# A change to a kernel

A Trainium2 kernel in raw Bass. Each change is traced through the code before it is run; then its result is given, and at the end why.

## The inputs

From the reference program:

~~~python
D_MODEL = 1024
BATCH = 1
SEQ = 512
DEPTH = 2
N_MIXERS = 2
EPS = 1e-6
POOL_WINDOWS = (2, 4, 8, 16)
N_POOL_GROUPS = len(POOL_WINDOWS)
POOL_GROUP_DIM = D_MODEL // N_POOL_GROUPS
HEAD_DIM = 64
N_HEADS = D_MODEL // HEAD_DIM
D_ATTN = N_HEADS * HEAD_DIM
ATTN_PATTERNS = ((128, 1), (512, 4), (2048, 16))
N_ATTN_GROUPS = len(ATTN_PATTERNS)
HEAD_GROUPS = tuple(N_HEADS // N_ATTN_GROUPS + (1 if g < N_HEADS % N_ATTN_GROUPS else 0) for g in range(N_ATTN_GROUPS))
ROPE_THETA = 10000.0
D_FF = -(-8 * D_MODEL // (3 * 256)) * 256
N_POOL_LAYERS = (DEPTH + 1) // 2
N_ATTN_LAYERS = DEPTH // 2
NEG_INF = -1e30
MIX_WIDTH = D_MODEL
SGU_CHUNK = 128
SGU_WIDTH = MIX_WIDTH // 2
SGU_GROUPS = 4
SGU_GROUP_DIM = SGU_WIDTH // SGU_GROUPS
ATT_WIDTH = MIX_WIDTH - SGU_WIDTH
ATT_HEAD_DIM = 64
ATT_HEADS = ATT_WIDTH // ATT_HEAD_DIM
IDX_HEADS = 4
IDX_HEAD_DIM = 64
TOPK_MAX = 256
ROPE_THETA_2 = 500000.0
ROPE_FRACTION = 4
D_FF_2 = 2816
Q_BLOCK = 128
RMS_EPS = 1e-6
def setup_inputs(seed=0):
    out = dict(first_inputs(seed))
    for name, value in second_inputs(seed + 1).items():
        if name != "x":
            out[name + "_2"] = value
    return out
def setup_inputs(seed=0):
    import zlib
    import numpy as np
    out = dict(_drawn_inputs(seed))
    spreads = {}
    factors = {'ada_b_2': 3.999,
     'norm_ffn1_2': 8.0,
     'norm_mix_2': 6.584,
     'sgu_b_2': 8.0,
     'norm_ffn2_2': 8.0,
     'final_norm_2': 2.73}
    for name, (base, spread) in spreads.items():
        noise = np.random.default_rng([zlib.crc32(name.encode()), seed]).standard_normal(out[name].shape)
        drawn = base * np.exp(spread * noise) if base else spread * noise
        out[name] = __import__('jax').numpy.asarray(drawn.astype(out[name].dtype))
    for name, factor in factors.items():
        out[name] = (out[name] * factor).astype(out[name].dtype)
    return out
~~~

## The kernel

This version passes the check below. Parts that the changes do not touch are left out, as marked.

~~~python
from contextlib import ExitStack
import numpy as np
import concourse.bass as bass
from concourse import mybir
P = 128
S = 512
D = 1024
KC = D // P
NB = S // P
DFF = 2816
NF = DFF // P
HD = 64
# ... lines 13 to 27 left out
HEAD_GROUPS = ((0, 6), (6, 11), (11, 16))
TOPK = 128
SGU_GROUPS = 4
IDX_HEADS = 4
N_MOD = 9
# ... lines 33 to 39 stand in the diff
OFF_U, OFF_VA, OFF_Q, OFF_K, OFF_V, OFF_IQ, OFF_IK, OFF_IW = 0, 512, 1024, 1536, 2048, 2560, 2816, 2880
VEC_ROWS = {}
_at = 0
for _name, _n in (("norm_mix", 16), ("norm_ffn", 16), ("norm_final", 8), ("pool_scale", 8), ("c", 8),
                  ("f1", 16), ("mix2", 16), ("f2", 16), ("final2", 8)):
# ... lines 45 to 81 left out
def two_pi_parts():
    left, parts = 2.0 * np.pi, []
    for bits in (9, 9, 9):
# ... lines 85 to 87 left out
        parts.append(float(c))
        left -= c
    parts.append(float(np.float32(left)))
    return parts
def program(nc, x, norm_mix, norm_ffn, norm_final, pool_w_in, pool_w_group, pool_scale, pool_w_out,
# ... lines 93 to 95 left out
    with ExitStack() as ctx:
# ... lines 97 to 126 left out
        mod = place("mod", [P, 2 * N_MOD * KC])
        coefs = place("coefs", [P, 2, 5, KC])
# ... lines 129 to 134 left out
        shift_sums = place("shift_sums", [P, 2, 2, 4])
# ... lines 136 to 220 left out
        s_used = sem("slab_used_by_pe")
        s_x = sem("x_chunk_ready")
# ... lines 223 to 237 left out
        s_adastep = sem("ada_partial_sum")
# ... lines 239 to 241 left out
        s_mod = sem("modulation_ready")
# ... lines 243 to 331 left out
        N0, R0 = {}, {}
        for name, n in [("pool_in", 8), ("group", 2), ("pool_out", 8), ("ffn0", 66), ("proj0", 24), ("out0", 8),
                        ("ffn1", 66), ("ffn2", 66), ("proj1", 23), ("out1", 8), ("ffn3", 66), ("ffn4", 66),
# ... lines 335 to 360 left out
        H0 = {name: 8 * i for i, name in enumerate(
            ["n0", "n1", "n2", "attn0", "n3", "n5", "n6", "attn1", "n7", "n8", "n9", "attn2", "n10"])}
        KEPT = [{1: "n3", 2: "n5", 3: "n7", 4: "n8", 5: "n10"}[f] for f in BLOCKED]
        HT0 = {name: 8 * i for i, name in enumerate(["n3", "n5", "n6", "n7", "n8", "n9", "n10"])}
# ... lines 365 to 398 left out
        LAST_STEP = {h: s for s, (h, _, _) in enumerate(A0)}
# ... lines 400 to 404 left out
        ATT = [dict(nh=16, u0=0, h0=0, nu=len(A0), b=a1), dict(nh=8, u0=len(A0), h0=16 - len(O_VECTOR), p0=16, nu=32, b=a2),
               dict(nh=8, u0=len(A0) + 32, h0=24 - len(O_VECTOR), p0=48, nu=32, b=a2)]
# ... lines 407 to 438 left out
        for u in range(32):
            RING.append(("probs", u))
            if u in (11, 19, 27):
                RING.append(("coefs", u // 8 - 1))
        RING_AT = {entry: i for i, entry in enumerate(RING)}
# ... lines 444 to 453 left out
        def _(sp):
# ... lines 455 to 473 left out
            def load_list(name, srcs, c):
                for j, src in enumerate(srcs):
                    load(R0[name] + j, src, shape=c)
            def load_ffn(f):
                nb = R0[f"ffn{f}"]
                g, u = kview(gate_of[f]), kview(up_of[f])
                if f in BLOCKED:
                    for j, w in enumerate((g, g, u, u)):
# ... lines 482 to 491 left out
                    for j, src in enumerate(down_slabs(down_of[f])):
                        load(nb + 44 + j, src, shape=512)
                    return
                with sp.Fori(0, NF // 2) as i:
                    for j, w in enumerate((g, g, u, u)):
                        half = j % 2
                        load(nb + j, w[:, 4 * half:4 * half + 4, bass.ds(i * 256, 256)], i, shape=256)
                for j, src in enumerate(down_slabs(down_of[f])):
# ... lines 500 to 504 left out
            for j, src in enumerate(by_pair[7:8] + by_pair[4:6] + by_pair[2:4] + by_pair[0:2]):
# ... lines 506 to 513 left out
            for layer in range(2):
# ... lines 515 to 518 left out
                for j, src in enumerate(pairs_of(w, OFF_IQ, 1)):
# ... lines 520 to 530 left out
                for j, src in enumerate(rest):
# ... lines 532 to 542 left out
        def _(pool):
            def ada_loads(u0, u1):
                def halves(u, i=0):
                    w = kview(ada_w_2[u // ADA_UNITS])
                    for half in range(2):
                        if u:
# ... lines 549 to 554 stand in the diff
            def mix_tables(m):
                pool.wait_ge(s_used, N0[f"proj{m}"])
                if m == 0:
                    pool.wait_ge(s_adastep, 8 * ADA_DOWN[1][0][0])
                    pool.dma_start(a1["cos"][:], rope_c.rearrange("p (n s) -> p n s", s=S)).then_inc(s_phaseld, 16)
# ... lines 560 to 564 left out
                pool.dma_start(a2["causal"][:], masks_c[3]).then_inc(s_phaseld, 16)
                pool.dma_start(a2["masks"][:, 0, 0:P], masks_c[3, :, 0:P]).then_inc(s_phaseld, 16)
                pool.dma_start(a2["sguw"][:], sgu_w_2[l].rearrange("g t s -> t g s")).then_inc(s_phaseld, 16)
                pool.dma_start(a2["bbc"][:].rearrange("p g t -> p (g t)"),
                               sgu_b_2[l].rearrange("g t -> (g t)")[None, :].to_broadcast([P, 4 * P]))\
# ... lines 570 to 577 stand in the diff
                pool.wait_ge(s_actT, AT0[f"proj{m}"] + i + 1)
                if i >= 2:
                    pool.wait_ge(s_rot, RO0[m] + i - 1)
                for h in (0, HD):
                    for to, src in ((h, h + rows), (h + rows, h)):
# ... lines 583 to 597 left out
            ada_loads(0, ADA_DOWN[1][0][0])
# ... lines 599 to 601 left out
            for f in (1, 2):
                pool.wait_ge(s_used, N0[f"ffn{f}"] + 74)
                ada_loads(ADA_DOWN[f][0][0], ADA_DOWN[f + 1][0][0])
            positions(1)
            mix_tables(1)
            for i in range(11):
                swap_halves(1, i)
            for j in range(*POOL_LO):
# ... lines 610 to 616 stand in the diff
                swap_halves(2, i)
            for j in range(*POOL_LO):
                project_lo(2, j)
            pool.wait_ge(s_alo, ACT0[5] + NF)
            pool.dma_start(final_gain, final_norm_2[None, :].to_broadcast([P, D])).then_inc(s_gain, 16)
        PHASE_LD = [64, 64 + 64, 64 + 128]
        @block.scalar
        def _(act):
            steps = [0]
            def link(ins):
                steps[0] += 1
                ins.then_inc(s_act, 1)
                act.wait_ge(s_act, steps[0])
            def split_hi(nb, i=0):
# ... lines 631 to 637 left out
                if nb >= SPL:
                    act.wait_ge(s_used, nb - SPL + 1 + 4 * i)
                nc.scalar.activation(w_hi[:, nb % SPL, :], raw_slab(nb), ACT.Copy).then_inc(s_hi, 1)
            def square_chunk(q, k):
                if q == 5:
                    total, part, size = work[:, 0, :], work[:, 1 + (k - 1) % 2, :], gain_col("norm_final", k)
                else:
                    act.wait_ge(s_x, 8 * q + k + 1)
                    total, part, size = sumsq[:], sq[:, (k - 1) % 2, :], 1.0
# ... lines 647 to 652 left out
                else:
                    if k >= 3:
                        act.wait_ge(s_sum, sum_count(q, k - 2))
                    nc.scalar.activation(part, xT[:, k, :], ACT.Square, scale=size).then_inc(s_sq, 1)
# ... lines 657 to 659 left out
            def gained_hi(q, k):
                act.wait_ge(s_x, 8 * q + k + 1)
# ... lines 662 to 668 left out
            def token_squares(b):
                act.wait_ge(s_xin[1], 16 * NB)
                link(nc.scalar.activation(row_squares[:, b, :], x_nat[:, b, :], ACT.Square, scale=D ** -0.5, accum_out=sd4[:, 3, b:b + 1]))
# ... lines 672 to 677 left out
            def norm_tail(q, hname, shift):
# ... lines 679 to 687 left out
                base = H0[hname]
                for k in range(KC):
                    act.wait_ge(s_htmp, HT0[hname] + k + 1)
                    src = h_f[:, k, :] if hname in KEPT else work[:, k % 4, :]
                    if shift is None:
# ... lines 693 to 699 stand in the diff
                for k in ks:
                    square_chunk(q, k)
                    if q == 4:
                        square_chunk(5, k)
                    if q in SCALED_AFTER:
                        gained_hi(q, k)
            def act_his(f, kk):
# ... lines 707 to 710 left out
                else:
                    for c in (2 * kk, 2 * kk + 1):
                        act.wait_ge(s_used, m + (1, 2, 4, 5)[(c - 6) // 4] + 1)
                for c in (2 * kk, 2 * kk + 1):
                    nc.scalar.activation(act_hi[:, c, :], act_f[:, c, :], ACT.Copy).then_inc(s_ahi, 1)
            def blocked_ffn(f):
                n, r, o = N0[f"ffn{f}"], R0[f"ffn{f}"], order(f)
                shift = {1: None, 2: 0, 3: 48, 4: 72, 5: 120}[f]
                l, which = (shift // 72, shift % 72 // 48) if shift is not None else (0, 0)
                def product_hi(p, j, i):
# ... lines 721 to 728 left out
                    if p == 0 and j < 3 and isinstance(i, int) and i == 0:
                        if j == 2:
                            act.wait_ge(s_used, n + 4)
                    else:
                        act.wait_ge(s_used, m - SLOT_BACK[j] + 1 + 14 * i)
                    nc.scalar.activation(product_slab(f, j)[0], src, ACT.Copy).then_inc(s_hi, 1)
                def sum_hi(x):
# ... lines 736 to 739 left out
                    for k in range(4):
                        if shift is None:
                            nc.scalar.activation(s_tile[:, x, 0, k, :], sum_f[:, x, k, :], ACT.Copy).then_inc(s_shi, 1)
                            continue
                        add = shift_sums[:, l, which, k:k + 1] if x == 0 else mod[:, shift + 4 + k:shift + 5 + k]
                        nc.scalar.activation(s_tile[:, x, 0, k, :], sum_f[:, x, k, :], ACT.Identity, bias=add).then_inc(s_shi, 1)
                def body(p, i, last=False):
                    m, e, muls = n + 4 + 7 * p, 30 * o + 3 * p, 22 * o + 2 * (p + 1)
                    one = bank[(1 + p) % 2]
                    act.wait_ge(s_used, m + 1 + 14 * i)
# ... lines 750 to 754 left out
                    act.wait_ge(s_used, m + 2 + 14 * i)
# ... lines 756 to 758 left out
                    act.wait_ge(s_used, m + 3 + 14 * i)
# ... lines 760 to 772 left out
                    act.wait_ge(s_used, m + 7 + 14 * i)
# ... lines 774 to 782 left out
                for c in range(2):
                    act.wait_ge(s_used, n + 2)
# ... lines 785 to 794 left out
            def ffn(f, q_next):
                nb, at, dt, aa = N0[f"ffn{f}"], AT0[f"ffn{f}"], DT0[f"ffn{f}"], ACT0[f]
                def body(i, first=False):
# ... lines 798 to 801 left out
                    for c in range(2):
# ... lines 803 to 805 left out
                        else:
                            act.wait_ge(s_used, nb + 2 + 4 * i)
# ... lines 808 to 862 left out
            def project(m, groups, bufs):
# ... lines 864 to 872 left out
                def staged_tiles(g, tiles):
                    for c, (kind, idx) in enumerate(tiles):
                        act.wait_ge(s_used, n + slabs)
# ... lines 876 to 893 left out
                for g, (slabs, tiles) in enumerate(groups + [(0, [])]):
# ... lines 895 to 926 left out
                    if rotary:
                        staged += len(tiles)
                        turned = tiles
                        continue
                    if m == 0 and tiles:
                        for _, idx in tiles:
                            act.wait_ge(s_used, n)
# ... lines 934 to 938 left out
                    for kind, idx in turning:
                        if m == 0:
# ... lines 941 to 943 left out
                            continue
# ... lines 945 to 953 left out
                    if m == 0:
                        continue
                    for kind, idx in tiles:
                        act.wait_ge(s_used, n)
                        src = bank[2 * (g % 2) + idx % 2][:]
                        if kind == "u":
                            nc.scalar.activation(bufs["uT"][:, idx, :], src, ACT.Gelu).then_inc(s_actT, 1)
                            continue
# ... lines 962 to 965 left out
            def mix(m):
                t = ATT[m]
                u0, b_, nu, nh = t["u0"], a2, t["nu"], t["nh"]
                out = N0[f"out{m}"]
                def probs_hi(u):
                    n = (u // 8 + 1) * P
                    act.wait_ge(s_tr, u0 + u + 1)
# ... lines 973 to 994 left out
                for u in range(nu):
                    n = (u // 8 + 1) * P
                    act.wait_ge(s_masked, u0 + u + 1)
                    if u >= 2:
                        act.wait_ge(s_tr, u0 + u - 1)
# ... lines 1000 to 1088 left out
            link(nc.scalar.activation(vec[:], bank[5][:, 0:N_VEC], ACT.Copy))
# ... lines 1090 to 1098 left out
            link(nc.scalar.activation(adab[:], bank[5][:, P:P + 2 * N_MOD * KC], ACT.Copy))
            split_hi(nb + 3)
            nc.scalar.activation(cact[:], vec[:, VEC_ROWS["c"]:VEC_ROWS["c"] + KC], ACT.Silu).then_inc(s_vec, 1)
            for j in range(4):
                if j < 3:
                    split_hi(nb + 4 + 2 * j)
                for n, c in enumerate((6 - 2 * j, 7 - 2 * j)):
# ... lines 1106 to 1110 left out
            for j in range(2):
                split_hi(nb + j + 2)
                for c in range(4 - 4 * j, 8 - 4 * j):
                    act.wait_ge(s_used, nb + j + 1)
# ... lines 1115 to 1157 left out
        def _(dve):
            steps = [0]
            V = nc.vector
            def link(ins):
                steps[0] += 1
                ins.then_inc(s_dve, 1)
                dve.wait_ge(s_dve, steps[0])
# ... lines 1165 to 1170 left out
            def add_square(q, k):
# ... lines 1172 to 1176 left out
                if q == 5:
                    total, part = work[:, 0, :], work[:, 1 + (k - 1) % 2, :]
                else:
                    total, part = sumsq[:], sq[:, (k - 1) % 2, :]
                V.tensor_tensor(total, total, part, ALU.add).then_inc(s_sum, 1)
                if q == 4:
                    add_square(5, k)
            def rstd_columns(q):
                inv = sd4[:, 1, :]
                if q == 5:
                    first = sd4[:, 3, :]
                    dve.wait_ge(s_mean, nth(q) - 1)
                    link(V.tensor_scalar(first, bank[7][:, 0:NB], EPS, None, ALU.add))
                    link(V.reciprocal(inv, first))
                    V.tensor_tensor(first, bank[7][:, NB:2 * NB], inv, ALU.mult).then_inc(s_ratio, 1)
                    dve.wait_ge(s_sd, nth(q))
                    link(V.reciprocal(inv, sd4[:, 0, :]))
# ... lines 1194 to 1204 left out
            def norm_tail(q, hname, gains, shift, ahead):
# ... lines 1206 to 1212 left out
                for k in range(KC + 1):
# ... lines 1214 to 1218 left out
                    if k:
                        c = k - 1
                        dve.wait_ge(s_hhi, base + c + 1)
                        sh = 0.0 if shift is None else mod[:, shift + c:shift + c + 1]
                        V.scalar_tensor_tensor(out=h_lo[:, c, :], in0=normed(c), scalar=sh,
                                               in1=h_hi[:, c, :].bitcast(F32), op0=ALU.add, op1=ALU.subtract)\
                            .then_inc(s_hlo, 1)
            def residual(c, src, gate):
                V.scalar_tensor_tensor(out=xT[:, c, :], in0=src, scalar=1.0 if gate is None else gate[:, c:c + 1],
                                       in1=xT[:, c, :], op0=ALU.mult, op1=ALU.add).then_inc(s_x, 1)
# ... lines 1229 to 1232 left out
            def blocked_ffn(f):
                n, r, o = N0[f"ffn{f}"], R0[f"ffn{f}"], order(f)
                shift = {1: None, 2: 0, 3: 48, 4: 72, 5: 120}[f]
                l, which = (shift // 72, shift % 72 // 48) if shift is not None else (0, 0)
# ... lines 1237 to 1262 left out
                def sum_lo(x):
# ... lines 1264 to 1267 left out
                    for k in range(4):
                        dve.wait_ge(s_shi, 10 * o + 4 * x + k + 1)
                        if shift is None:
                            add = 0.0
                        else:
                            add = shift_sums[:, l, which, k:k + 1] if x == 0 else mod[:, shift + 4 + k:shift + 5 + k]
                        V.scalar_tensor_tensor(out=s_tile[:, x, 1, k, :], in0=sum_f[:, x, k, :], scalar=add,
                                               in1=s_tile[:, x, 0, k, :].bitcast(F32), op0=ALU.add, op1=ALU.subtract).then_inc(s_slo, 1)
                def body(p, i, last=False):
# ... lines 1277 to 1279 left out
                    def add(at, src, j, copied):
                        dve.wait_ge(s_evac, e + copied + 6 * i)
                        dve.wait_ge(s_used, m + j + 1 + 14 * i)
                        V.tensor_tensor(work[:, at, :], work[:, at, :], src[:], ALU.add).then_inc(s_comb, 1)
# ... lines 1284 to 1295 left out
                    add(0, bank[3], 3, 1)
                    product_lo(p, 6, i)
                    add(1, one, 4, 2)
# ... lines 1299 to 1304 left out
                    add(2, bank[2], 5, 3)
# ... lines 1306 to 1318 left out
                V.tensor_tensor(sum_f[:, 0], block(0, 256), block(4, 256), ALU.add).then_inc(s_ssum, 1)
# ... lines 1320 to 1331 left out
                for c in range(2):
                    dve.wait_ge(s_sil, 22 * o + c + 1)
                    dve.wait_ge(s_used, n + 4)
# ... lines 1335 to 1344 left out
            def ada_half(done, half, i=0):
                dve.wait_ge(s_adaload[half], 16 * (done + 1) + 16 * i)
                for j in range(4):
                    k = 4 * half + j
                    if k:
                        dve.wait_ge(s_adastep, 8 * done + k + 8 * i)
# ... lines 1351 to 1353 left out
                    else:
                        ins = V.scalar_tensor_tensor(out=ada_acc[:], in0=w, scalar=cact[:, k:k + 1], in1=ada_acc[:],
                                                     op0=ALU.mult, op1=ALU.add)
                    ins.then_inc(s_adastep, 1)
            def ada_sum(done, turned, i=0):
                dve.wait_ge(s_adastep, 8 * done + 8 + 8 * i)
                V.transpose(turned, ada_acc[:]).then_inc(s_adaturn, 1)
                dve.wait_ge(s_adaturn, done + 1 + i)
                V.tensor_reduce(ada_cols[:], turned.rearrange("p (b r) -> p b r", r=32), AX_X, ALU.add).then_inc(s_adacols, 1)
            def ada_out(done, src, i=0):
                dve.wait_ge(s_adamm, done + 1 + i)
                for r in range(4):
                    rows = slice(32 * r, 32 * r + 32)
                    ins = V.tensor_tensor(mod[rows, bass.ds(i * 4 + 4 * done, 4)],
                                          src[rows, 0:S // 32].rearrange("p (j r) -> p r j", r=4)[:, r, :],
                                          adab[rows, bass.ds(i * 4 + 4 * done, 4)], ALU.add)
                ins.then_inc(s_mod, 1)
            def ffn(f, q_next, gate):
                nb, at, dt, aa = N0[f"ffn{f}"], AT0[f"ffn{f}"], DT0[f"ffn{f}"], ACT0[f]
                def ada_in_down(s):
                    for u, start, after in ADA_DOWN.get(f, ()):
                        if s == after:
                            ada_out(u, bank[0 if after < 11 else 4])
                    for u, start, after in ADA_DOWN.get(f, ()):
# ... lines 1378 to 1382 left out
                def body(i, ada, first=False):
# ... lines 1384 to 1393 left out
                    if f < 2:
                        for c in range(2):
                            dve.wait_ge(s_used, nb + 2 + 4 * i)
# ... lines 1397 to 1405 left out
                    if f < 2:
                        for c in range(2):
                            dve.wait_ge(s_used, nb + 4 + 4 * i)
                            V.tensor_tensor(work[:, 2 + c, :], bank[2 + c][:], rstd_all[:], ALU.mult).then_inc(s_up, 1)
                    for c in range(2):
# ... lines 1411 to 1414 left out
                        else:
                            dve.wait_ge(s_used, nb + 4 + 4 * i)
# ... lines 1417 to 1420 left out
                                        act_hi[:, bass.ds(i * 2 + c, 1), :].bitcast(F32), ALU.subtract).then_inc(s_alo, 1)
                if f in BLOCKED:
                    blocked_ffn(f)
                    nb += 30
                else:
                    body(0, False, True)
# ... lines 1427 to 1433 stand in the diff
                    else:
                        dve.wait_ge(s_used, nb + 44 + 11 * (half + 1))
                for s in range(22):
                    if f in BLOCKED and s + 3 < NF // 2:
                        act_los(f, s + 3)
                    if s < (21 if q_next is None or q_next in SCALED_AFTER else 20):
                        split_lo(nb + 44 + s + 2)
                    if f == 2 and 7 <= s < 11:
                        dve.wait_ge(s_wide, 2)
                        for k in (2 * s - 14, 2 * s - 13):
                            V.scalar_tensor_tensor(out=xT[:, k, :], in0=xT[:, k, :], scalar=gain("norm_final")[:, k:k + 1],
                                                   in1=rstd_all[:], op0=ALU.mult, op1=ALU.mult).then_inc(s_x, 1)
                    if f in (2, 4) and 15 <= s < 20:
                        rope_tables(f // 2, s - 15)
                    ahead = len(ADA_DOWN.get(f, ())) > 2
                    if 11 + ahead <= s < 15:
                        c = s - 11
                        down_done(0, c)
# ... lines 1452 to 1458 stand in the diff
                    if 12 <= s < 16 and q_next is not None:
                        add_square(q_next, s - 12)
                        if q_next in SCALED_AFTER:
                            gained_lo(q_next, s - 12)
                if q_next is None:
# ... lines 1464 to 1467 left out
                for c in range(4, 8):
                    down_done(1, c - 4)
                    residual(c, bank[c - 4][:], gate)
# ... lines 1471 to 1475 left out
                    return
                if q_next not in SCALED_AFTER:
                    split_lo(nb + 66)
                    return
# ... lines 1480 to 1499 stand in the diff
                    if j < 3 or q_next in SCALED_AFTER:
                        split_lo(nb + 2 * j + 2)
                    if j < 3:
                        split_lo(nb + 2 * j + 3)
                    for c in (2 * j, 2 * j + 1):
                        dve.wait_ge(s_used, nb + 2 * j + 2)
                        residual(c, bank[OUT_BANK[name] + c % 4][:], gate)
# ... lines 1507 to 1516 left out
            def rope_tables(m, step):
                pi = float(np.float32(3.1415925))
                r, ang, t, pos = (side["ang"][:, j, :] for j in range(4))
                if step == 0:
                    dve.wait_ge(s_pos, 16 * m)
                    link(V.tensor_copy(t, pos.bitcast(I32)))
                    link(V.tensor_scalar(ang, t, small[:, 64:65], None, ALU.mult))
                    return
                j, quarter = (0, 0.25) if step <= 2 else (1, 0.0)
                if step % 2:
                    magic = 1.5 * 2.0 ** 23
                    link(V.tensor_scalar(t, ang, 1.0 / (2.0 * np.pi), quarter, ALU.mult, ALU.add))
                    link(V.tensor_scalar(t, t, magic, None, ALU.add))
                    link(V.tensor_scalar(t, t, -magic, None, ALU.add))
                    return
                src = ang
                for part in two_pi_parts():
                    link(V.scalar_tensor_tensor(out=r, in0=t, scalar=-part, in1=src, op0=ALU.mult, op1=ALU.add))
                    src = r
                if quarter:
                    link(V.tensor_scalar(r, r, float(np.pi / 2), None, ALU.add))
                V.tensor_scalar(side["cos"][:, j, :], r, pi, -pi, ALU.min, ALU.max).then_inc(s_tab, 1)
                dve.wait_ge(s_tab, 2 * (m - 1) + j + 1)
                if step == 4:
                    link(V.memset(side["swap"][:], 0.0))
            def project(m, groups, bufs):
# ... lines 1543 to 1546 left out
                def scaled_values(tiles, masks=0):
                    first = post[0]
                    post[0] += len(tiles)
                    for n, (_, idx) in enumerate(tiles):
# ... lines 1551 to 1559 left out
                    for n, (_, idx) in enumerate(tiles):
# ... lines 1561 to 1579 left out
                def rotate(tiles):
                    for kind, idx in tiles:
# ... lines 1582 to 1584 left out
                        link(V.tensor_tensor(swap, swap, bufs["cos"][:, 1, :], ALU.mult))
                        V.tensor_tensor(rot, rot, swap, ALU.add).then_inc(s_rot, 1)
# ... lines 1587 to 1602 left out
                def take_rotated(g, tiles, first):
                    for c, (kind, idx) in enumerate(tiles):
# ... lines 1605 to 1614 left out
                def index_sums(x0):
                    for x in (x0, x0 + 1):
# ... lines 1617 to 1624 left out
                        V.scalar_tensor_tensor(out=w, in0=work[:, x % 2, 0:(b + 1) * P], scalar=bufs["wi"][:, b, h:h + 1],
                                               in1=bufs["causal"][:, TRI[b]:TRI[b + 1]] if h == 0 else w,
                                               op0=ALU.mult, op1=ALU.add).then_inc(s_idx, 1)
                turned = []
                for g, (slabs, tiles) in enumerate(groups):
                    rotary = tiles[0][0] in ROTATED
                    for j in range(slabs):
# ... lines 1632 to 1639 left out
                        if m == 0 and slot == 1:
# ... lines 1641 to 1643 left out
                            link(ins)
# ... lines 1645 to 1650 left out
                        if j == 0:
                            for n_t, t in enumerate(turned):
# ... lines 1653 to 1679 left out
                    if rotary:
                        turned = tiles
                        continue
# ... lines 1683 to 1697 left out
            def topk_round(bufs, blocks):
# ... lines 1699 to 1702 left out
                for n, b in enumerate(blocks):
# ... lines 1704 to 1709 left out
            def sgu(m, bufs, g):
# ... lines 1711 to 1714 left out
                link(V.tensor_tensor(dst.rearrange("p (n t) -> p n t", t=P), mixed[:].rearrange("p (n t) -> p n t", t=P),
                                     bufs["bbc"][:, g:g + 1, :].to_broadcast([P, NB, P]), ALU.add))
# ... lines 1717 to 1722 left out
            def mask_scores(m, u):
# ... lines 1724 to 1727 left out
                dve.wait_ge(s_scmm, ATT[m]["u0"] + u + 1)
                scores = bank[MIX_BANKS[u % 3]][:, 0:n]
                V.tensor_tensor_reduce(out=scores, in0=scores,
                                       in1=a2["masks"][:, 0, TRI[b]:TRI[b + 1]], scale=-(HD ** -0.5), scalar=3e38,
                                       op0=ALU.add, op1=ALU.min, accum_out=a2["nmx"][:, u:u + 1]).then_inc(s_masked, 1)
            def mix(m, gate):
                t = ATT[m]
                u0, bufs, nu, nh = t["u0"], a2, t["nu"], t["nh"]
                out = N0[f"out{m}"]
                def probs_lo(u):
                    n = (u // 8 + 1) * P
                    dve.wait_ge(s_pth, u0 + u + 1)
                    V.tensor_tensor(bufs["PTl"][:, u % 3, 0:n], ring_bank("probs", u)[:, 0:n],
                                    bufs["PTh"][:, u % 3, 0:n].bitcast(F32), ALU.subtract).then_inc(s_pt, 1)
                def inverse_sums(b):
                    dve.wait_ge(s_exp, u0 + 8 * b + 8)
                    dens = bufs["den"][:, 8 * b:8 * b + 8]
                    V.reciprocal(dens, dens).then_inc(s_on, 1)
                def scale_block(b):
                    dve.wait_ge(s_otr, OT0[m] + b + 1)
                    dve.wait_ge(s_o, t["h0"] + 2 * b + 2)
                    coefs_at = ring_bank("coefs", b) if b < NB - 1 else bank[6]
# ... lines 1750 to 1765 left out
                def add_part(c):
                    if c % 2 == 0:
                        dve.wait_ge(s_even, 8 * (m - 1) + c // 2 + 1)
                    else:
                        dve.wait_ge(s_used, out + c // 2 + 1)
                    V.scalar_tensor_tensor(out=xT[:, c, :], in0=bank[7 - 2 * (c % 2)][:], scalar=gate[:, c:c + 1],
                                           in1=xT[:, c, :], op0=ALU.mult, op1=ALU.add).then_inc(s_part, 1)
# ... lines 1773 to 1802 left out
            def out_rest(name, q_next, gate):
                nb, e = N0[name], 8 * (int(name[3:]) - 1) + 4
                split_lo(nb + 5)
                for j in range(4):
                    if j < 2:
                        split_lo(nb + 6 + j)
                    for c in (2 * j, 2 * j + 1):
                        if c % 2 == 0:
                            dve.wait_ge(s_even, e + j + 1)
                        else:
                            dve.wait_ge(s_used, nb + 4 + j + 1)
                        residual(c, bank[c % 4][:], gate)
# ... lines 1815 to 1817 left out
            def mask_step(s):
                dve.wait_ge(s_scmm, s + 1)
                for u, _, _, off, n, mask in A0[s][2]:
                    scores = bank[STEP_BANKS[s % 4]][:, off:off + n]
                    ins = V.tensor_tensor_reduce(out=scores, in0=scores, in1=a1["masks"][:, mask:mask + n], scale=-(HD ** -0.5),
                                                 scalar=3e38, op0=ALU.add, op1=ALU.min, accum_out=sum_col(0, u))
                ins.then_inc(s_masked, 1)
            def dilated_attention():
# ... lines 1826 to 1877 left out
                for g, (lo, hi) in enumerate(HEAD_GROUPS):
# ... lines 1879 to 1900 left out
            link(V.memset(winA[:, :, 0:16], 0.0))
            link(V.memset(uP[:, :, 0:16], 0.0))
            dve.wait_ge(s_const, 32)
            nb = N0["pool_in"]
            for k in range(KC):
                dve.wait_ge(s_xtr, k + 1)
                V.tensor_copy(xT[:, k, :], bank[X_BANKS[k % 4]][:]).then_inc(s_x, 1)
# ... lines 1908 to 1921 left out
            link(V.tensor_copy(rstd_all[:], bank[7][:]))
# ... lines 1923 to 1926 left out
            def window(j, n):
# ... lines 1928 to 1931 left out
                for step in range(g + 1):
                    sh, dst = 2 ** step, winA[:, step % 2, :]
                    before = winA[:, (step - 1) % 2, :] if step else uP[:, c, :]
                    link(V.tensor_tensor(dst[:, 16:16 + S], before[:, 16:16 + S], before[:, 16 - sh:16 + S - sh], ALU.add))
                    src = dst[:, 16:16 + S]
                link(V.tensor_tensor(src[:, 0:16], src[:, 0:16], small[:, 16 * g:16 * g + 16], ALU.mult))
# ... lines 1938 to 1945 left out
            for j in range(4):
                dve.wait_ge(s_used, nb + 2 * j + 2)
                for n, c in enumerate((6 - 2 * j, 7 - 2 * j)):
# ... lines 1949 to 1959 left out
            for j in range(2):
                split_lo(nb + j + 2)
                for n, c in enumerate(range(4 - 4 * j, 8 - 4 * j)):
# ... lines 1963 to 1974 left out
            norm_tail(5, "n5", coefs[:, 0, 0, :], 0, N0["ffn2"] + 1)
            for l in range(2):
                q = 5 + 3 * l
                ffn(2 + 2 * l, q + 1, coefs[:, l, 3, :])
                norm_tail(q + 1, ["n6", "n9"][l], coefs[:, l, 1, :], 72 * l + 24, N0[f"proj{1 + l}"] + 1)
                project(1 + l, A2_GROUPS, a2)
                mix(1 + l, mod[:, 72 * l + 40:72 * l + 48])
                out_rest(f"out{1 + l}", q + 2, mod[:, 72 * l + 40:72 * l + 48])
                norm_tail(q + 2, ["n7", "n10"][l], coefs[:, l, 2, :], 72 * l + 48, N0[f"ffn{3 + 2 * l}"] + 1)
                ffn(3 + 2 * l, q + 3 if l == 0 else None, coefs[:, l, 4, :])
                if l == 0:
                    norm_tail(8, "n8", coefs[:, 1, 0, :], 72, N0["ffn4"] + 1)
            b = NB - 1
            dve.wait_ge(s_second, NB)
            link(V.tensor_copy(work[:, 3, :], bank[4 + b][:]))
            link(V.tensor_tensor_reduce(out=work[:, 2, :], in0=bank[4 + b][:], in1=work[:, 3, :], scale=1.0, scalar=0.0,
                                        op0=ALU.mult, op1=ALU.add, accum_out=token_sums[:, NB + b:NB + b + 1]))
            dve.wait_ge(s_ssq, NB + 3)
            V.tensor_tensor(token_sums[:, 2 * NB:3 * NB], token_sums[:, 0:NB], token_sums[:, NB:2 * NB], ALU.add).then_inc(s_ratio, 1)
# ... lines 1994 to 2000 left out
        def _(pe):
# ... lines 2002 to 2012 left out
            def first_pair(nb, banks, mh, ml, hi_ready, lo_ready, between=None):
                def both(k, parts):
                    hi, lo = slab(nb + k // 4, 256)
                    for c in range(2):
                        at = slice(c * P, (c + 1) * P)
                        dst, wh, wl = bank[banks[c]][:], hi[:, k % 4, at], lo[:, k % 4, at]
                        if parts == "hi":
                            T.matmul(dst, wh, mh[:, k, :], start=k == 0, stop=False)
                            T.matmul(dst, wl, mh[:, k, :], start=False, stop=False)
                        else:
                            ins = T.matmul(dst, wh, ml[:, k, :], start=False, stop=k == KC - 1)
                            if k % 4 == 3 and c == 1:
                                ins.then_inc(s_used, 1)
# ... lines 2026 to 2036 left out
            def half_pair(nb, half, banks, mh, ml, ready=None, i=0, midway=None):
# ... lines 2038 to 2050 left out
                ins.then_inc(s_used, 1)
# ... lines 2052 to 2086 left out
            def mean(q):
                pe.wait_ge(s_x, 8 * (4 if q == 5 else q) + 4)
# ... lines 2089 to 2095 left out
            def blocked_ffn(f, hname):
# ... lines 2097 to 2104 left out
                def product(p, j, i):
# ... lines 2106 to 2131 left out
                    ins.then_inc(s_used, 1)
# ... lines 2133 to 2145 left out
            def ada_matmul(u, dst, i=0):
                pe.wait_ge(s_adacols, u + 1 + i)
                if u > 0 or not isinstance(i, int):
                    pe.wait_ge(s_mod, u + i)
                T.matmul(dst[:, 0:S // 32], quarter_sum[:], ada_cols[:], start=True, stop=True).then_inc(s_adamm, 1)
            def ffn(f, hname):
                nb, at, dt, aa = N0[f"ffn{f}"], AT0[f"ffn{f}"], DT0[f"ffn{f}"], ACT0[f]
                done = ADA_FIRST
                def body(i, ada, first=False):
# ... lines 2155 to 2157 left out
                    if first and f < 2:
                        pe.wait_ge(s_x, 8 * q + 6)
# ... lines 2160 to 2185 left out
                def down(half, kk, i=0, loop=False, signal=False, step=2):
# ... lines 2187 to 2191 left out
                    for c in range(4):
                        if f < 2 and half == 0 and kk == 0 and c == 3:
                            pe.wait_ge(s_mod, ADA_DOWN[f][0][0])
# ... lines 2195 to 2205 left out
                    ins.then_inc(s_used, 1)
                units = ADA_DOWN.get(f, ())
                for n in range(22 if units else 0):
                    half, kk = n // 11, n % 11
                    if n == 11:
                        pe.wait_ge(s_mod, max(u for u, _, after in units if after < 11) + 1)
                    down(half, kk, signal=kk == 10)
                    for u, _, after in units:
# ... lines 2214 to 2220 stand in the diff
                            pe.wait_ge(s_gate, NF)
                        ada_matmul(u, bank[0 if n < 11 else 4])
                if units:
                    pe.wait_ge(s_mod, units[-1][0] + 1)
                    return
                for half in range(2):
# ... lines 2227 to 2230 left out
                    if f == 5 and half == 1:
                        pe.wait_ge(s_x, 8 * 11 + 4)
# ... lines 2233 to 2238 left out
            def out_phase(name, mh, ml, ready, free, between=None):
# ... lines 2240 to 2242 left out
                for j in range(4):
                    if j >= 2:
                        pe.wait_ge(s_x, free_x[name] + 2 * (j - 1))
# ... lines 2246 to 2251 left out
            def project(m, groups, bufs, hname):
# ... lines 2253 to 2256 left out
                def posts(tiles):
                    for kind, idx, tile in tiles:
                        if kind not in ("v", "va"):
                            continue
# ... lines 2261 to 2273 left out
                def index_scores(x0):
# ... lines 2275 to 2281 left out
                    for n, (a, c) in enumerate((("iqTh", "ikTh"), ("iqTh", "ikTl"), ("iqTl", "ikTh"))):
# ... lines 2283 to 2287 left out
                for g, (slabs, tiles) in enumerate(groups):
# ... lines 2289 to 2293 left out
                    elif slabs == 2:
                        for half in range(2):
                            if m == 0 and g < 2 and half == 0:
                                pe.wait_ge(s_x, 8 * 2 + 6 + 2 * g)
# ... lines 2298 to 2306 left out
                    else:
# ... lines 2308 to 2312 left out
                        ins.then_inc(s_used, 1)
# ... lines 2314 to 2330 left out
                    pending = [(k, i, tiles_done + j) for j, (k, i) in enumerate(tiles)]
# ... lines 2332 to 2354 left out
            def scores(m, u):
                b, j = u // 8, u % 8 // 2
                if u >= 2:
                    pe.wait_ge(s_exp, ATT[m]["u0"] + u - 1)
                q, k = slice(b * P, (b + 1) * P), slice(0, (b + 1) * P)
                for n, (a, c) in enumerate((("qTh", "kTh"), ("qTh", "kTl"), ("qTl", "kTh"))):
# ... lines 2361 to 2366 left out
            def first_part(m, step):
# ... lines 2368 to 2384 left out
                if step % 8 == 7:
                    ins.then_inc(s_used, 1)
            def mix(m):
                t = ATT[m]
                u0, bufs, nu, nh = t["u0"], a2, t["nu"], t["nh"]
                def ring_free(kind, n):
                    i = RING_AT[kind, n]
                    if i >= 2:
                        before, v = RING[i - 2]
                        if before == "probs":
                            pe.wait_ge(s_pt, u0 + v + 1)
# ... lines 2396 to 2402 left out
                def values(u):
                    b, h = u // 8, u % 8
                    pe.wait_ge(s_pt, u0 + u + 1)
# ... lines 2406 to 2416 left out
                for u in range(nu):
                    for step in FILL.get(u, ()):
                        first_part(m, step)
                    pe.wait_ge(s_exp, u0 + u + 1)
# ... lines 2421 to 2426 left out
                    if ("coefs", u // 8 - 1) in RING_AT and u % 8 == 3:
                        ring_free("coefs", u // 8 - 1)
                        spread_coefs(u // 8 - 1, ring_bank("coefs", u // 8 - 1))
# ... lines 2430 to 2440 left out
            def out_rest(m):
                nb, end = N0[f"out{m}"] + 4, ATT[m]["u0"] + ATT[m]["nu"]
                pe.wait_ge(s_pt, end)
                pe.wait_ge(s_exp, end)
                for i in range(4):
                    if i >= 2:
                        pe.wait_ge(s_x, free_x[f"out{m}"] + 2 * (i - 1))
# ... lines 2448 to 2457 left out
                    ins.then_inc(s_used, 1)
            def step_scores(s):
# ... lines 2460 to 2462 left out
                for i, (_, q, k, off, n, _) in enumerate(blocks):
                    for t, (a, c) in enumerate((("qTh", "kTh"), ("qTh", "kTl"), ("qTl", "kTh"))):
# ... lines 2465 to 2470 left out
            def dilated_attention():
# ... lines 2472 to 2494 left out
                for s in range(n_steps):
                    if s >= 2:
                        pe.wait_ge(s_pt, s - 1)
                    keep_warm({0: 6, 2: 6, 3: 4, 6: 6, 7: 6, 9: 6, 11: 6}.get(s, 0), 2 + s % 2)
# ... lines 2499 to 2530 left out
            def turn_x(k):
                if k >= 4:
                    pe.wait_ge(s_x, k - 3)
# ... lines 2534 to 2557 left out
            pe.wait_ge(s_x, 8)
# ... lines 2559 to 2564 left out
            for j in range(2):
# ... lines 2566 to 2579 left out
                ins.then_inc(s_used, 1)
# ... lines 2581 to 2602 left out
            for c in range(4, 8):
                pe.wait_ge(s_x, 8 * 11 + c + 1)
# ... lines 2605 to 2629 left out
~~~

## The check

Each version is built for the chip and then run in the instruction-level simulator with its race detector on. The run must end, and the outputs must be finite and agree with the reference within bounds. A version can fail by a data race, a semaphore race, a deadlock, NaN or inf, wrong values, a read of memory that it has not written, or a refusal by the build. The simulator fills memory that was never written with NaN and refuses most reads of bytes that still belong to an earlier tile. The race detector takes semaphore waits and drains, with what follows from them, as order. Queue order serves between TensorE's matmuls and transposes, except in the row-tile case below; on another engine it does not order a compute instruction's write after an earlier compute instruction's read, whatever the distance. It also counts as data races, when nothing orders them, two engines on one PSUM bank and 32-partition quadrant, reads included; two matmuls from different row tiles of one tiling mode into one bank and quadrant; and two Pool instructions in which different Q7 cores both read or both write the same 16 partitions, the cores being counted from each operand's start partition. A wait on an engine's compute instruction covers its earlier compute instructions. Most reads of SBUF or PSUM bytes last written under another tensor's name are refused, padding included.

## Change 1, to the kernel above

~~~diff
--- before.py
+++ after.py
@@ -33,7 +33,7 @@
 ADA_FIRST = -1
 ADA_DOWN = {}
 _at = 10
-for _f, _starts in ((0, (0, 2, 4, 6, 8, 11, 14, 17)), (1, (1, 3, 5, 7, 10, 12, 14, 17)), (2, (1, 5)), (3, (1, 3, 5, 7, 10, 12, 14, 17))):
+for _f, _starts in enumerate(((0, 4, 8, 11, 14, 17), (1, 4, 8, 11, 14, 17), (1, 4, 8, 11), (1, 4, 8, 11, 14, 17), (1, 4, 8, 11))):
     ADA_DOWN[_f] = [(_at + _n, _s, _s + 3) for _n, _s in enumerate(_starts)]
     _at += len(_starts)
 ADA_UNITS = 2 * N_MOD
@@ -549,6 +549,9 @@
                             pool.wait_ge(s_adastep, 8 * (u - 1) + 4 * half + 4 + 8 * i)
                         pool.dma_start(ada_w[:, half], w[:, 4 * half:4 * half + 4, bass.ds(i * 512 + u % ADA_UNITS * 512, 512)])\
                             .then_inc(s_adaload[half], 16)
+                if u0 < ADA_UNITS < u1:
+                    ada_loads(u0, ADA_UNITS)
+                    u0 = ADA_UNITS
                 halves(u0)
                 with pool.Fori(0, u1 - u0 - 1) as i:
                     halves(u0 + 1, i)
@@ -570,8 +573,7 @@
                     .then_inc(s_phaseld, 16)
             def positions(m):
                 pool.wait_ge(s_used, N0[f"ffn{2 * m}"] + 74)
-                if m == 1:
-                    pool.wait_ge(s_adastep, 8 * ADA_DOWN[3][0][0])
+                pool.wait_ge(s_adastep, 8 * (ADA_DOWN[3][0][0] if m == 1 else 2 * ADA_UNITS))
                 pool.dma_start(side["ang"][:, 3, :].bitcast(I32), positions_2[0:1, :].to_broadcast([P, S])).then_inc(s_pos, 16)
             def swap_halves(m, i):
                 rows = HD // 2 if m == 0 else HD // 8
@@ -610,7 +612,9 @@
                 project_lo(1, j)
             pool.wait_ge(s_pv, ATT[2]["p0"])
             pool.wait_ge(s_used, N0["ffn3"] + 74)
-            ada_loads(ADA_DOWN[3][0][0], 2 * ADA_UNITS)
+            ada_loads(ADA_DOWN[3][0][0], ADA_DOWN[4][0][0])
+            pool.wait_ge(s_used, N0["ffn4"] + 74)
+            ada_loads(ADA_DOWN[4][0][0], 2 * ADA_UNITS)
             positions(2)
             mix_tables(2)
             for i in range(11):
@@ -693,7 +697,7 @@
                         nc.scalar.activation(h_hi[:, k, :], src, ACT.Copy).then_inc(s_hhi, 1)
                     else:
                         if k == 0:
-                            act.wait_ge(s_mod, 18 if shift < 72 else 36)
+                            act.wait_ge(s_mod, {72: 24, 96: 30, 120: 36}.get(shift, 18))
                         nc.scalar.activation(h_hi[:, k, :], src, ACT.Identity,
                                              bias=mod[:, shift + k:shift + k + 1]).then_inc(s_hhi, 1)
             def residual_squares(q, ks):
@@ -1427,7 +1431,7 @@
                     with dve.Fori(1, NF // 2) as i:
                         body(i, True)
                 if f == 1:
-                    modulation_gains(0)
+                    modulation_gains(0, (0, 1, 2))
                 def down_done(half, c):
                     if c < 3:
                         dve.wait_ge(s_down, 6 * f + 3 * half + c + 1)
@@ -1452,7 +1456,9 @@
                         residual(c, bank[4 + c][:], gate)
                     ada_in_down(s)
                     if f == 3 and s == 20:
-                        modulation_gains(1)
+                        modulation_gains(1, (0, 1))
+                    if f == 4 and s == 14:
+                        modulation_gains(1, (2,))
                     if ahead and s == 10:
                         down_done(0, 0)
                         residual(0, bank[4][:], gate)
@@ -1480,20 +1486,22 @@
                 split_lo(nb + 67)
                 add_square(q_next, 7)
                 gained_lo(q_next, 7)
-            def modulation_gains(l):
+            def modulation_gains(l, parts):
                 m = 72 * l
-                dve.wait_ge(s_mod, 18 * (l + 1))
+                dve.wait_ge(s_mod, 18 * l + 6 * parts[-1] + 6)
                 for n, (vecname, sc) in enumerate((("f1", 8), ("mix2", 32), ("f2", 56))):
+                    if n not in parts:
+                        continue
                     r = VEC_ROWS[vecname] + 8 * l
                     ins = V.scalar_tensor_tensor(out=coefs[:, l, n, :], in0=mod[:, m + sc:m + sc + 8], scalar=1.0,
                                                  in1=vec[:, r:r + 8], op0=ALU.add, op1=ALU.mult)
                     if l == 0 and n == 0:
                         link(ins)
                         V.tensor_tensor(coefs[:, 0, 0, :], coefs[:, 0, 0, :], gain("norm_final"), ALU.mult)
-                for n, s in enumerate((0, 48)):
-                    V.tensor_tensor(shift_sums[:, l, n, :], mod[:, m + s:m + s + 4], mod[:, m + s + 4:m + s + 8], ALU.add)
-                V.tensor_scalar(coefs[:, l, 3, :], mod[:, m + 16:m + 24], 0.5, None, ALU.mult)
-                link(V.tensor_scalar(coefs[:, l, 4, :], mod[:, m + 64:m + 72], 0.5, None, ALU.mult))
+                for part, n, s, gate in ((0, 0, 0, 16), (2, 1, 48, 64)):
+                    if part in parts:
+                        V.tensor_tensor(shift_sums[:, l, n, :], mod[:, m + s:m + s + 4], mod[:, m + s + 4:m + s + 8], ALU.add)
+                        link(V.tensor_scalar(coefs[:, l, 3 + n, :], mod[:, m + gate:m + gate + 8], 0.5, None, ALU.mult))
             def out_phase(name, q_next, gate):
                 nb, dt = N0[name], DT0[name]
                 for j in range(4):
@@ -2214,7 +2222,7 @@
                         if after != n:
                             continue
                         if n >= 11:
-                            pe.wait_ge(s_x, 8 * (2, 4, 6, 8)[f] + 1)
+                            pe.wait_ge(s_x, 8 * (2, 4, 6, 8, 9)[f] + 1)
                         elif f in BLOCKED:
                             pe.wait_ge(s_mul, 22 * order(f) + 22)
                         else:
~~~

### Trace

1. Hunks in order.
 - `ADA_DOWN` becomes starts for f = 0..4 of 6, 6, 4, 6, 4 units; this renumbers units for `s_adaload`, `s_adastep`, `s_adacols`, `s_adamm`, `s_mod`.
 - `ada_loads` splits a range that crosses `ADA_UNITS` (18).
 - `positions(m)` waits on `s_adastep` for m = 2 also.
 - Pool loads for f = 3 and f = 4 become separate, with a `s_used` wait at `N0["ffn4"] + 74`.
 - ScalarE `s_mod` waits become 18, 24, 30, 36 by shift.
 - DVE call in f = 1 becomes `modulation_gains(0, (0, 1, 2))`.
 - Calls for layer 1 are split: parts (0, 1) in f = 3 at s = 20, part (2,) in f = 4 at s = 14.
 - `modulation_gains` takes parts, waits `18 * l + 6 * parts[-1] + 6`, writes `coefs` and `shift_sums` part by part.
 - The PE `s_x` table gains an entry for f = 4.

2. Unit numbering. `_at = 10` at the start. Before: f0 has 8 units 10..17, f1 has 18..25, f2 has 26 and 27, f3 has 28..35. After: f0 has 10..15, f1 has 16..21, f2 has 22..25, f3 has 26..31, f4 has 32..35. Both end at 36 = 2 * `ADA_UNITS`. Units 0..9 come from the loop `with dve.Fori(1, NF // 2) as i: body(i, True)`: ten trips with `ADA_FIRST = -1`, so -1 + 1 = 0 up to -1 + 10 = 9. The PE line `pe.wait_ge(s_mod, ADA_DOWN[f][0][0])` for f = 0 asks for 10, which agrees with ten units after that loop. The total closes.

3. `ada_loads` split. The call for f = 1 is `ada_loads(16, 22)`: 16 < 18 < 22, so it recurses as (16, 18), then goes on with (18, 22). (16, 18) does `halves(16)` and a Fori of one trip for unit 17; (18, 22) does `halves(18)` and three trips. Weight index `u // ADA_UNITS` is 0, 0, 1, 1 and the column offset restarts at 18. The split is needed and sound. `ada_loads(0, 16)`, (22, 26), (26, 32) and (32, 36) do not cross 18.

4. `s_mod` at each gain computation. The only printed increment is in `ada_out`: `ins.then_inc(s_mod, 1)`, one per unit, on DVE. At the end of f = 0 the count is units 0..15, that is 16. The PE's closing wait `pe.wait_ge(s_mod, units[-1][0] + 1)` for f = 0 is also 16. Before the change it was 18.
 Then DVE enters `ffn(1, ...)`. Its order is printed: `if f in BLOCKED: blocked_ffn(f)` / `else: body...`, then `if f == 1: modulation_gains(0, (0, 1, 2))`, then `def down_done`, then `for s in range(22):`, in which `ada_in_down(s)` is called. The new wait is `dve.wait_ge(s_mod, 18 * l + 6 * parts[-1] + 6)` = 0 + 12 + 6 = 18.
 Question: can `s_mod` reach 18 before the s loop of f = 1?

5. Who makes units 16 and 17. With starts (1, 4, ...) and after = start + 3, unit 16 has `ada_out` at s = 4 and unit 17 at s = 7 of f = 1's down loop, both on DVE and both behind the wait for 18. The count stands at 16. No other engine is shown incrementing `s_mod`.
 Could `blocked_ffn(1)`, partly left out, make them early? The Pool side answers: for f = 1 the line is `pool.wait_ge(s_used, N0[f"ffn{f}"] + 74)` before `ada_loads(ADA_DOWN[f][0][0], ...)`. DVE adds 30 to `nb` for a blocked ffn, so 74 is `nb + 44`, the start of the down slabs. Unit 16's weights are thus not even requested until the products of f = 1 are through. `ada_out(16)` also needs `s_adamm` 17, from `ada_matmul(16, ...)`, which the PE issues at n = 4 of the down phase of f = 1. So these units belong to the down loop.
 Question: could the gains be queued yet not hold the later DVE work? `dve.wait_ge` is an explicit wait on DVE's own stream, and everything DVE issues afterwards comes after it; the Trainium skill calls the VectorE queue strict FIFO. The increments that would satisfy the wait come after it on the same engine. DVE therefore stops for ever at `s_mod` = 16, wanting 18.

6. How the others stop. The PE goes into the down phase of f = 1, where `ada_matmul(16)` waits `s_adacols` 17, written by DVE's `ada_sum`, which is never reached. ScalarE's later waits on `s_x` and `s_mod` starve as well. No engine outside DVE can raise `s_mod`, so the cycle is complete. This occurs on every schedule, since raw Bass keeps the written order.

7. Anything earlier, in f = 0? Units 10..15 have after 3, 7, 11, 14, 17, 20. At n = 11 the PE waits `s_mod` for max(u with after < 11) + 1 = 12; DVE gives units 10 and 11 at s = 3 and 7, so this closes. Unit 12 at n = 11 uses `bank[4]` after `s_x` 8 * 2 + 1 = 17; `ahead` is `6 > 2`, so `residual(0, bank[4][:], gate)` is issued at s = 10, ahead of `ada_out(12, bank[4])` at s = 11. Closed. `mix_tables(0)` waits `s_adastep` 8 * 16 = 128, reached by unit 15. Closed.

8. Layer 1 gains, for comparison. At f = 3, s = 20, `ada_in_down(20)` comes first and does unit 31, so `s_mod` is 32 against 18 + 6 + 6 = 30. At f = 4, s = 14, unit 35 has after = 14, so `s_mod` is 36 against 18 + 12 + 6 = 36. These would be met. ScalarE's 24 for shift 72, 30 for 96 and 36 for 120 all come after the units they need.

9. PE table and `ahead`. f2 and f4 now have 4 units, so `ahead` is true. f = 2 scales `xT` chunks at s = 7..10 (two per step), chunk 0 at s = 7, and `residual(0)` follows at s = 10. The PE waits 8 * 6 + 1 = 49 for f = 2 and 8 * 9 + 1 = 73 for f = 4, matching q_next of 6 and 9. `positions(2)` waits 8 * 36 = 288, the full count. These lines close.

10. Weighing. The f = 1 call kept its place before the down loop, but units 16 and 17 moved from f = 0's down phase into f = 1's. DVE then waits for 18 while holding the two increments behind the wait. The fault is certain and reached in the second ffn, before any of the layer 1 changes run. The forecast is a hang.

Verdict before the run: it deadlocks (chance of passing: 3 in 100).

### Result

The version deadlocked.

~~~text
DeadlockException: Deadlock detected!
simulate(): machine quiescent with 14 timeline(s) still parked — deadlock:
  Core 0: DVE waits for an instruction of its own.
  The program has branches, so an instruction said to be still to come may never run.
  Core 0: DVE is stuck at I-6874 (TensorScalarPtr, kernel.py:1496): modulation_ready (Sem134) is 16 and must be >= 18. DVE I-6940 (TensorTensor, kernel.py:1371) would add 1, but comes 38 instructions after this wait, on the same engine; 19 more instructions would add to it.
  Core 0: PE 
~~~

## Trying a fix

Step 5 found it: DVE parks at `modulation_ready` 16 of 18, and the missing increments from `ada_out`, units 16 and 17, follow 38 and more instructions later. The PE line is cut. The gains must follow `ada_in_down(7)`, yet precede `norm_tail(5, ...)`; the earliest such place is chosen.

~~~diff
--- before.py
+++ after.py
@@ -1431,6 +1431,4 @@
                     with dve.Fori(1, NF // 2) as i:
                         body(i, True)
-                if f == 1:
-                    modulation_gains(0, (0, 1, 2))
                 def down_done(half, c):
                     if c < 3:
@@ -1456,4 +1454,6 @@
                         residual(c, bank[4 + c][:], gate)
                     ada_in_down(s)
+                    if f == 1 and s == 7:
+                        modulation_gains(0, (0, 1, 2))
                     if f == 3 and s == 20:
                         modulation_gains(1, (0, 1))
~~~

At s = 7 `ada_in_down` has issued unit 17, so `s_mod` reaches 18 without anything behind the wait. The PE issues that unit's matmul at n = 7. The first printed reader of the layer 0 gains comes after `ffn(1, ...)`. The remaining risk is a hidden fault in the new four-unit paths of f = 2 and f = 4, whose bodies are partly left out; the printed counts close, so a pass is likely. Chance of passing: 80 in 100.

The patched version passed the check.

The run confirms the early wait as the fault and bears out the counts for f = 2 and f = 4 that the forecast left as a risk; the patched version was not run on a chip. The patch cures the fault: the wait for 18 now follows `ada_out` of unit 17. It gives up the gains' place ahead of the down loop, and no unit moves. A later s, such as 20 as for f = 3, also precedes `norm_tail(5, ...)`.

## Why change 1 failed

The deciding rule comes from the code and the message: an engine cannot pass a wait that needs increments which it issues later itself. Before the change f = 0 had eight units, 10 to 17, so the count was already full when DVE entered `ffn(1, ...)`. The Trainium skill's page on debugging hangs names unsatisfiable semaphore waits as a cause of hangs, so a chip would hang as well (not run).

The trace in hindsight. The forecast of the trace was right, and steps 4 and 5 decided it. Step 5 rested partly on left-out lines of `blocked_ffn` and `ada_in_down`; the result settles that no unit is made earlier.

In step 6 the stop of PE and ScalarE is inferred, since the message is cut off after "PE". The PE likely stops before `ada_matmul(16)`, at n = 2 of the down phase: `split_lo(nb + 44 + s + 2)` for that slab is issued at s = 0, also behind DVE's wait, though the waits inside `down` are left out.

The patched version bears out steps 3, 7, 8 and 9 in the simulator: the split loads, the waits of 30 and 36 for layer 1, and the `s_x` entry 9 run through.

To carry over. When work units are redistributed among phases, recount the semaphore at every fixed-threshold wait, and check that the increments it needs are neither issued later by the waiting engine itself nor made, on another engine, by work that depends on its later instructions.
